# A change to a kernel

A Trainium2 kernel in raw Bass. Each change is traced through the code before it is run; then its result is given, and at the end why.

## The inputs

From the reference program:

~~~python
D_MODEL = 1024
BATCH = 1
SEQ = 256
DEPTH = 2
GRID_W = 64
CTX_LEN = 256
EPS = 1e-6
ROPE_THETA = 10000.0
Q_BLOCK = 128
D_MIX = D_MODEL
DA_HEADS = 4
DA_QK = 32
DA_V = 2 * DA_QK
DA_WIDTH = DA_HEADS * DA_V
DA_IN = 2 * DA_HEADS * 2 * DA_QK + DA_HEADS * DA_V
SSD_HEADS = 8
SSD_P = 64
SSD_INNER = SSD_HEADS * SSD_P
SSD_GROUPS = 2
SSD_STATE = 64
SSD_CONV = 3
SSD_CHUNK = 128
SSD_CONV_DIM = SSD_INNER + 2 * SSD_GROUPS * SSD_STATE
SSD_IN = SSD_INNER + SSD_CONV_DIM + 2 * SSD_HEADS
MLA_HEADS = 4
MLA_Q_RANK = 256
MLA_KV_RANK = 128
MLA_NOPE = 64
MLA_ROPE = 32
MLA_V = 64
MLA_WIDTH = MLA_HEADS * MLA_V
MLA_IN = MLA_Q_RANK + MLA_KV_RANK + MLA_ROPE
MLA_SCALE = (MLA_NOPE + MLA_ROPE) ** -0.5
IN_WIDTH = DA_IN + SSD_IN + MLA_IN
N_EXPERTS = 16
N_GROUPS = 4
TOP_K = 2
D_EXPERT = 512
kernel_name = 'hybrid_dit_diffattn_ssd_mla_moe'
~~~

The reference program's inputs, by name, type and shape:

~~~text
x: float32 [1, 256, 1024]
c: float32 [1, 1024]
ctx: float32 [1, 256, 1024]
c_ctx: float32 [1024]
norm_mix_g: float32 [2, 1024]
norm_ffn_g: float32 [2, 1024]
w_mod: float32 [2, 1024, 6144]
b_mod: float32 [2, 6144]
w_in: float32 [2, 1024, 2480]
w_out: float32 [2, 1024, 1024]
da_lambda: float32 [2, 4, 32]
da_subln_g: float32 [2, 64]
ssd_conv_w: float32 [2, 3, 768]
ssd_conv_b: float32 [2, 768]
ssd_dt_bias: float32 [2, 2, 8]
ssd_a_log: float32 [2, 2, 8]
ssd_d: float32 [2, 8]
ssd_norm_g: float32 [2, 512]
mla_q_norm_g: float32 [2, 256]
mla_kv_norm_g: float32 [2, 128]
mla_w_uq: float32 [2, 256, 384]
mla_w_ukv: float32 [2, 128, 512]
router_w: float32 [1024, 16]
router_bias: float32 [16]
exp_w_gate: float32 [2, 16, 1024, 512]
exp_w_up: float32 [2, 16, 1024, 512]
exp_w_down: float32 [2, 16, 512, 1024]
final_norm_g: float32 [1024]
~~~

## The kernel

This version passes the check below. Parts that the changes do not touch are left out, as marked.

~~~python
import math
from contextlib import ExitStack
import numpy as np
import concourse.bass as bass
from concourse import mybir
ALU = mybir.AluOpType
ACT = mybir.ActivationFunctionType
F32 = mybir.dt.float32
I32 = mybir.dt.int32
AX = mybir.AxisListType
P = 128
DM = 1024
# ... lines 13 to 16 left out
DEPTH = 2
GRID_W = 64
EPS = 1e-6
DA_H, DA_QK, DA_V = 4, 32, 64
# ... lines 21 to 29 left out
V_BMOD, V_GMIX, V_GFFN, V_CONVW, V_CONVB, V_QG, V_KVG, V_FING, V_SSDG, V_SUBG, V_CCTX, V_C, NVEC = (
    0, 48, 56, 64, 82, 88, 90, 91, 99, 103, 104, 112, 120)
B_DTB, B_ALOG, B_D, B_LAM, B_RB, NB = 0, 16, 32, 40, 168, 184
C_ID, C_MF, C_MB, C_ROT, C_COS, C_SIN, C_MROT, C_MCOS, C_MSIN, C_PE, C_PG, C_IOTA, C_TOK, NCONST = (
    0, 128, 256, 384, 512, 768, 1024, 1152, 1408, 1664, 1680, 1684, 1812, 1816)
RING = 4
SLOT = 4096
PER_EXPERT = 3
GROUP = 4
GATHERS = 4
# ... lines 40 to 45 stand in the diff
    c = np.zeros((P, NCONST), np.float32)
    i = np.arange(P)
    c[:, C_ID:C_ID + P] = np.eye(P)
    c[:, C_MF:C_MF + P] = i[:, None] <= i[None, :]
    c[:, C_MB:C_MB + P] = i[:, None] >= i[None, :]
    half = DA_QK // 2
    for m in range(P):
        if m % DA_QK < half:
# ... lines 54 to 75 left out
def lam_init(layer):
    return 0.8 - 0.6 * math.exp(-0.3 * layer)
def attention_units(layer):
    return [(kind, t, hh, NCTX if P * t < NCTX else T)
            for t in range(0 if layer == 0 else NCTX // P, TT) for kind in ("da", "ml") for hh in range(DA_H)]
def state_steps(layer):
    return [(0, 0, 1), (1, 1, 0), (0, 1, 2), (1, 0, 3), (0, 2, 3), (1, 3, 2)]
def chunk_place(kind, n):
    if kind == 2:
# ... lines 85 to 90 stand in the diff
    def by(self, instruction):
        instruction.then_inc(self.sem, 1)
        self.n += 1
        return self.n
def hybrid_dit_kernel(nc, consts, x, c, ctx, c_ctx, norm_mix_g, norm_ffn_g, w_mod, b_mod, w_in, w_out, da_lambda,
                      da_subln_g, ssd_conv_w, ssd_conv_b, ssd_dt_bias, ssd_a_log, ssd_d, ssd_norm_g, mla_q_norm_g,
                      mla_kv_norm_g, mla_w_uq, mla_w_ukv, router_w, router_bias, exp_w_gate, exp_w_up, exp_w_down,
                      final_norm_g, out):
    with ExitStack() as stack:
        def sb(name, *shape, dtype=F32):
            return stack.enter_context(nc.sbuf_tensor(name, list(shape), dtype))
        sems = {}
        def S(name, layer=None):
            key = name if layer is None else f"{name}_{layer}"
            if key not in sems:
                sems[key] = stack.enter_context(nc.semaphore(key))
            return sems[key]
        FIRST_T = [0, 2]
# ... lines 109 to 116 left out
        vec = sb("vec", P, DEPTH, NVEC)
# ... lines 118 to 122 left out
        wuq = sb("wuq", P, 2, DA_H * HD)
# ... lines 124 to 126 left out
        small = sb("small", P, 64)
# ... lines 128 to 138 left out
        def take(n, where=None):
            a = at[0] if where is None else where
            if where is None:
                at[0] += n
            return arena[:, a:a + n]
        xbc = take(6 * T).rearrange("p (m t) -> p m t", t=T)
        v_da = take(TT * 256).rearrange("p (t n) -> p t n", n=256)
        z = take(TT * 512).rearrange("p (t n) -> p t n", n=512)
        qk = take(4 * T).rearrange("p (m t) -> p m t", t=T)
        qm = take(4 * T).rearrange("p (h t) -> p h t", t=T)
        km = take(4 * T).rearrange("p (h t) -> p h t", t=T)
        v_ml = take(TT * 256).rearrange("p (t n) -> p t n", n=256)
        b_tok = take(TT * P).rearrange("p (t n) -> p t n", n=P)
        state = take(2 * TT * 256).rearrange("p (d t n) -> p d t n", d=2, n=256)
        tmp_at = at[0]
        ew = take(2 * 1024).rearrange("p (d h i) -> p d h i", d=2, i=P)
        xdt = take(2 * 512).rearrange("p (d n) -> p d n", d=2)
        gm = take(512).rearrange("p (d g i) -> p d g i", d=2, i=P)
        y_acc = take(512)
        y_two = take(512)
# ... lines 159 to 169 stand in the diff
        rope_tmp = take(256, tmp_at + 8 * T)
        assert tmp_at + 8 * T + 256 <= 21760
        y_tok = take(TT * DM, 0).rearrange("p (t n) -> p t n", n=DM)
        y_tok2 = take(TT * DM, TT * DM).rearrange("p (t n) -> p t n", n=DM)
        moe_at = 2 * TT * DM
        x_slots = take(GATHERS * DM, 0).rearrange("p (b n) -> p b n", b=GATHERS)
        x_t = take(2 * DM, moe_at + 2 * DM).rearrange("p (b k s) -> p b k s", b=2, s=P)
        y_slots = take(2 * DM, moe_at + 4 * DM).rearrange("p (b n) -> p b n", b=2)
        onehot = take(GROUP * TT * P, moe_at + 6 * DM).rearrange("p (b s) -> p b s", s=P)
        silu_g = take(DE, moe_at + 8 * DM)
        hid = take(DE, moe_at + 8 * DM + DE)
        hid_t = take(DE, moe_at + 9 * DM).rearrange("p (f s) -> p f s", s=P)
        u_tok = y_tok2
        vecrows = take(DEPTH * P, moe_at).rearrange("p (l n) -> p l n", l=DEPTH)
        tok = y_tok
        u_rows = [nc.dram_tensor(f"u_rows{l}", (T - P * FIRST_T[l], DM), F32, kind="Internal").ap() for l in range(DEPTH)]
        y_rows = [nc.dram_tensor(f"y_rows{l}", (2 * T, DM), F32, kind="Internal").ap() for l in range(DEPTH)]
        ps = stack.enter_context(nc.psum_tensor("ps", [P, 8, 512], F32))
# ... lines 188 to 195 left out
        after = [("in", 1, n, 0) for n in ("x", "bcv", "dtm", "qk", "z")] + [("out", 1, n, 0) for n in range(2)]
# ... lines 197 to 204 left out
        def landed_count(i):
            start = second if i >= second else 0
            return 16 * sum(2 if j in pairs else 1 for j in range(start, i + 1) if j % RING == i % RING)
# ... lines 208 to 211 left out
        units0 = len(attention_units(0))
        entry = {}
        released = {}
        filled, evacuated = S("bank_filled"), S("bank_evacuated")
        vec_loads, bcast_loads = [], []
        for l in range(DEPTH):
# ... lines 218 to 231 left out
            for a in range(2):
                vec_loads.append((vecrows[V_SUBG:V_SUBG + 1, l, 64 * a:64 * a + 64],
# ... lines 234 to 241 left out
        def alone(engine):
            engine.sem_inc(S("carriers"), 1)
        @block.tensor
        def _(pe):
# ... lines 246 to 249 left out
            def open_bank(name):
                i = len(entry)
                entry[name] = i
                if i >= 2:
                    pe.wait_ge(evacuated, i - 1)
                return ps[:, i % 2, :]
            def close_bank(last):
                last.then_inc(filled, 1)
            def read_back(name):
                pe.wait_ge(evacuated, entry[name] + 1)
            def tr(dst, src):
                n = src.shape[0]
                return nc.tensor.transpose(dst, src, ident[0:n, 0:n])
# ... lines 263 to 368 left out
            def rotate(l):
                for m in range(4):
                    read_back(f"qk{l}{m}")
                    bank = open_bank(f"qkrot{l}{m}")
                    close_bank(nc.tensor.matmul(bank[:, 0:NLAT], cst[:, C_ROT:C_ROT + P], qk[:, m, NCTX:T],
                                                start=True, stop=True))
                for hh in range(DA_H):
                    read_back(f"qm{l}{hh}")
                    bank = open_bank(f"qmrot{l}{hh}")
                    close_bank(nc.tensor.matmul(bank[0:HD, 0:NLAT], cst[0:HD, C_MROT:C_MROT + HD],
                                                qm[0:HD, hh, NCTX:T], start=True, stop=True))
                read_back(f"kr{l}")
                bank = open_bank(f"krrot{l}")
                close_bank(nc.tensor.matmul(bank[NOPE:HD, 0:NLAT],
                                            cst[NOPE:HD, C_ROT + NOPE:C_ROT + HD], km[NOPE:HD, 0, NCTX:T],
                                            start=True, stop=True))
            def scan(l):
                first = FIRST_T[l]
                pe.wait_ge(S("xbc_ready"), 6 * l + 6)
                spare(1)
                for t in range(TT):
                    bank = open_bank(f"xs{l}{t}")
                    for m in range(4):
                        last = tr(bank[:, P * m:P * m + P], xbc[:, m, P * t:P * t + P])
                    close_bank(last)
                bank = open_bank(f"btok{l}")
                for t in range(TT):
                    last = tr(bank[:, P * t:P * t + P], xbc[:, 4, P * t:P * t + P])
                close_bank(last)
                spare(1)
                pe.wait_ge(S("da_ready"), l + 1)
                bank = open_bank(f"cum{l}")
# ... lines 401 to 403 left out
                close_bank(nc.tensor.matmul(bank[:, 64:128], ones[:, :], sc[:, 2, :], start=True, stop=True))
                read_back(f"btok{l}")
                spare(2)
                for n, (d, t, _) in enumerate(state_steps(l)):
                    pe.wait_ge(S("xde_ready", l), n + 1)
                    bank = open_bank(f"state{l}{n}")
# ... lines 410 to 412 left out
                    close_bank(last)
                    spare(1)
                for i, t in enumerate(range(first, TT)):
                    for g in range(2):
                        bank = open_bank(f"cb{l}{t}{g}")
# ... lines 418 to 420 left out
                        close_bank(last)
                    for d in range(2):
# ... lines 423 to 426 left out
                        for b in range(2):
                            last = nc.tensor.matmul(ps[:, 2 + b, :], ones[:, :],
# ... lines 429 to 436 left out
                    for d in range(2):
                        pe.wait_ge(S("w_ready", l), 2 * i + d + 1)
                        for hh in range(SSD_H):
                            last = nc.tensor.matmul(ps[:, 4, 64 * hh:64 * hh + 64], ew[:, d, hh, :],
                                                    xdt[:, d, 64 * hh:64 * hh + 64], start=(d == 0 and hh == 0),
                                                    stop=(d == 1 and hh == 7), skip_group_check=True)
                        for g in range(2):
                            r = slice(64 * g, 64 * g + 64)
                            last = nc.tensor.matmul(ps[:, 5 + g, 256 * d:256 * d + 256], xbc[r, 5, P * t:P * t + P],
# ... lines 446 to 449 left out
                    spare(1)
                y_transposes(l, TT - 1, TT - first)
            def y_transposes(l, t, count):
                pe.wait_ge(S("y_normed", l), count)
                bank = open_bank(f"yT{l}{t}")
                for m in range(4):
                    last = tr(bank[:, P * m:P * m + P], y_acc[:, P * m:P * m + P])
# ... lines 457 to 469 stand in the diff
                            for m in range(2):
                                r = slice(r0 + 32 * m, r0 + 32 * m + 32)
                                last = nc.tensor.matmul(ps[:, pair + m, 0:nk], qk[r, hh // 2, P * t:P * t + P],
                                                        qk[r, 2 + hh // 2, 0:nk], start=True, stop=True)
                        else:
# ... lines 475 to 518 stand in the diff
                        name = f"mix{l}{4 * n + m}"
                        bank = open_bank(name)
                        for k in range(KT):
                            last = nc.tensor.matmul(bank[:, 0:T - c0], w[:, k, P * m:P * m + P], u[:, k, c0:T],
                                                    start=(k == 0), stop=(k == KT - 1))
                        close_bank(last)
                    free_chunk(("out", l, n, 0), name)
            def router(l):
                bank = open_bank(f"logits{l}")
                for i, t in enumerate(range(FIRST_T[l], TT)):
# ... lines 529 to 533 left out
                close_bank(last)
            def to_rows(l):
                for t in range(FIRST_T[l], TT):
                    for half in range(2):
                        bank = open_bank(f"ut{l}{t}{half}")
                        for m in range(4):
                            last = tr(bank[:, P * m:P * m + P], u[:, 4 * half + m, P * t:P * t + P])
                        close_bank(last)
            def places(l):
                tiles = range(FIRST_T[l], TT)
                pe.wait_ge(S("chosen_ready"), l + 1)
                bank = open_bank(f"places{l}")
                chosen = rt[:, 11, :, :]
                for t in tiles:
                    for t2 in range(FIRST_T[l], t):
                        nc.tensor.matmul(bank[:, NE * t:NE * t + NE], ones[:, :], chosen[:, t2, :],
                                         start=(t2 == FIRST_T[l]), stop=False)
                    nc.tensor.matmul(bank[:, NE * t:NE * t + NE], tri[0], chosen[:, t, :],
                                     start=(t == FIRST_T[l]), stop=True)
                for t in tiles:
                    last = nc.tensor.matmul(bank[:, NE * TT:NE * TT + NE], ones[:, :], chosen[:, t, :],
                                            start=(t == FIRST_T[l]), stop=(t == TT - 1))
                close_bank(last)
            def experts(l):
                base, tiles = moe_base[l], range(FIRST_T[l], TT)
# ... lines 559 to 561 left out
                with pe.Fori(0, n_more + 1) as p:
                    with pe.Fori(0, NE // GROUP) as q:
                        for j in range(GROUP):
                            for i, t in enumerate(tiles):
                                k = j * nt + i
                                pe.wait_ge(S("onehot_ready", l), p * (NE * nt) + q * (GROUP * nt) + (k + 1))
                                last = nc.tensor.matmul(ps[:, 4, 3 * j:3 * j + 3], onehot[:, k, :],
# ... lines 569 to 578 left out
                    def turn_x(q, n, half):
# ... lines 580 to 584 left out
                        for m in range(4):
                            k = 4 * half + m
                            last = tr(ps[:, 4, P * m:P * m + P], x_slots[:, n % GATHERS, P * k:P * k + P])
                        last.then_inc(S("x_turned", l), 1)
                    def project_up(q, n, kind):
# ... lines 590 to 592 left out
                        for k in range(KT):
                            last = nc.tensor.matmul(ps[:, 2 * (n % 2) + kind, :], x_t[:, n % 2, k, :], w[:, k, :],
# ... lines 595 to 681 left out
        def _(dve):
            step = Tally(S("vector_step"))
            read = Tally(evacuated)
            def link(ins):
                dve.wait_ge(step.sem, step.by(ins))
            def claim(name):
                assert read.n == entry[name], (name, read.n, entry[name])
                dve.wait_ge(filled, read.n + 1)
                return ps[:, read.n % 2, :]
            def emptied(ins):
                read.by(ins)
            def own_read():
                dve.wait_ge(read.sem, read.n)
            v = nc.vector
            tt, ts, stt = v.tensor_tensor, v.tensor_scalar, v.scalar_tensor_tensor
            def modulation(part):
                l, g, kk = part
                group = DEPTH_GROUPS * l + g
                if kk == 3:
                    dve.wait_ge(S("mod_chunk_used"), 4 * group + 4)
                    v.tensor_copy(modrow[:, :], ps[:, MOD_BANK, :]).then_inc(S("modrow_ready"), 1)
# ... lines 703 to 705 left out
                tt(mod[:, l, 16 * g:16 * g + 16, :].rearrange("p (j s) c -> p j s c", s=4),
                   ps[:, MOD_BANK, :].rearrange("p (s j r) -> p j s r", s=4, j=4)[:, :, :, 0:2],
                   vec[:, l, 16 * g:16 * g + 16].rearrange("p (j s) -> p j s", s=4).unsqueeze(3)
                   .to_broadcast([P, 4, 4, 2]), ALU.add).then_inc(S("mod_placed"), 1)
# ... lines 710 to 776 left out
            def rotate(l):
# ... lines 778 to 784 left out
                v.tensor_copy(km[NOPE:HD, 1:4, :], km[NOPE:HD, 0:1, :].to_broadcast([ROPE, 3, T])).then_inc(
                    S("roped"), 1)
            def scan(l):
                first = FIRST_T[l]
                spare(1)
                stt(sc[:, 1, :], sc[:, 0, :], -1.0, sc[:, 0, :], ALU.mult, ALU.max).then_inc(S("dt_abs"), 1)
                dve.wait_ge(S("dt_exp"), 2 * l + 1)
                ts(sc[:, 3, :], sc[:, 2, :], 1.0, None, ALU.add).then_inc(S("dt_u"), 1)
# ... lines 793 to 804 left out
                stt(sc[:, 2, 32:64].rearrange("p (t h) -> p t h", t=TT),
                    sc[:, 1, 32:64].rearrange("p (t h) -> p t h", t=TT), -1.0,
                    sc[:, 7, 8:16].unsqueeze(1).to_broadcast([P, TT, SSD_H]), ALU.mult,
                    ALU.mult).then_inc(S("da_ready"), 1)
                for t in range(TT):
                    emptied(v.tensor_copy(xbc[:, 0:4, P * t:P * t + P],
                                          claim(f"xs{l}{t}").rearrange("p (m n) -> p m n", n=P)))
                emptied(v.tensor_copy(b_tok, claim(f"btok{l}").rearrange("p (t n) -> p t n", n=P)))
                spare(1)
                bank = claim(f"cum{l}")
                emptied(v.tensor_copy(sc[:, 8:10, :], bank[:, 0:128].rearrange("p (a n) -> p a n", n=64)))
                own_read()
# ... lines 817 to 824 left out
                for n, (d, t, nxt) in enumerate(state_steps(l)):
                    bank = claim(f"state{l}{n}")
                    for g in range(2):
                        r = slice(64 * g, 64 * g + 64)
                        dec = sc[r, 4, 32 * d + 8 * t + 4 * g:32 * d + 8 * t + 4 * g + 4]
                        last = tt(state[r, d, nxt, :].rearrange("p (h n) -> p h n", n=64),
                                  state[r, d, t, :].rearrange("p (h n) -> p h n", n=64),
                                  dec.unsqueeze(2).to_broadcast([64, 4, 64]), ALU.mult)
                    link(last)
                    emptied(tt(state[:, d, nxt, :], state[:, d, nxt, :], bank[:, 0:256], ALU.add))
                    spare(1)
                    own_read()
                dve.sem_inc(S("states_done"), 1)
                for i, t in enumerate(range(first, TT)):
                    if i:
                        dve.wait_ge(S("w_ready", l), 2 * i)
                    for g in range(2):
                        bank = claim(f"cb{l}{t}{g}")
                        for d in range(2):
                            last = tt(gm[:, d, g, :], bank[:, 0:P], tri[d], ALU.mult)
                        emptied(last)
                    for d in range(2):
                        n = 2 * i + d
                        dve.wait_ge(S("rows_cast", l), n + 1)
                        for hh in range(SSD_H):
                            last = ts(ew[:, d, hh, :], ps[:, 2 + hh // 4, P * (hh % 4):P * (hh % 4) + P],
# ... lines 851 to 858 left out
                    for d, dst in ((1, y_two), (0, y_acc)):
                        last = tt(dst.rearrange("p (g h n) -> p g h n", g=2, h=4),
                                  ps[:, 5:7, 256 * d:256 * d + 256].rearrange("p g (h n) -> p g h n", h=4),
                                  sc[:, 3, 32 * d + 8 * t:32 * d + 8 * t + 8].rearrange("p (g h) -> p g h", g=2)
                                  .unsqueeze(3).to_broadcast([P, 2, 4, SSD_P]), ALU.mult)
                    link(last)
                    link(tt(y_acc, y_acc, y_two, ALU.add))
                    tt(y_acc, y_acc, ps[:, 4, :], ALU.add).then_inc(S("y_banks_read", l), 1)
# ... lines 867 to 873 left out
                    ts(y_acc, y_acc, small[:, 0:1], None, ALU.mult).then_inc(S("y_normed", l), 1)
                y_turned(l, TT - 1)
            def y_turned(l, t):
                bank = claim(f"yT{l}{t}")
                for m in range(4):
                    last = ts(u[:, 2 + m, P * t:P * t + P], bank[:, P * m:P * m + P],
                              vec[:, l, V_SSDG + m:V_SSDG + m + 1], None, ALU.mult)
                emptied(last)
            def lam(l):
                lv = bcast[:, l, B_LAM:B_LAM + 128].rearrange("p (a b n) -> p a b n", a=2, b=2)
                link(tt(o_sq[:, 0:64].rearrange("p (a n) -> p a n", a=2), lv[:, :, 0, :], lv[:, :, 1, :], ALU.mult))
                v.tensor_reduce(small[:, 4:6], o_sq[:, 0:64].rearrange("p (a n) -> p a n", a=2), AX.X,
                                ALU.add).then_inc(S("lam_sums"), 1)
                dve.wait_ge(S("lam_exp"), l + 1)
                link(tt(small[:, 8:9], small[:, 7:8], small[:, 6:7], ALU.subtract))
                link(ts(small[:, 8:9], small[:, 8:9], lam_init(l), None, ALU.subtract))
            def attention(l):
# ... lines 891 to 897 stand in the diff
                        pair = 2 + 2 * (s % 2)
                        dve.wait_ge(S("scores_done"), units0 * l + s + 1)
# ... lines 900 to 945 stand in the diff
                    bank = claim(f"{name}{l}{m}")
                    off = c0 if name == "mix" else 0
                    for s in range(c0 // NCTX, 2):
                        a = NCTX * s
                        last = stt(h[:, m, a:a + NCTX], bank[:, a - off:a - off + NCTX],
                                   mod[:, l, gate + m, s:s + 1], h[:, m, a:a + NCTX], ALU.mult, ALU.add)
                    emptied(last)
            def router(l):
                f = FIRST_T[l]
# ... lines 955 to 958 left out
                bank = claim(f"logits{l}")[:, 0:TT * NE].rearrange("p (t e) -> p t e", e=NE)[:, f:TT, :]
                emptied(v.tensor_copy(lg, bank))
                for t in range(f, TT):
                    for half in range(2):
                        emptied(v.tensor_copy(u_tok[:, t, 512 * half:512 * half + 512], claim(f"ut{l}{t}{half}")))
                dve.wait_ge(S("logits_exp"), l + 1)
                link(ts(aff, aff, 1.0, None, ALU.add))
                link(v.reciprocal(aff, aff))
                link(tt(sel, aff, bcast[:, l, B_RB:B_RB + NE].unsqueeze(1).to_broadcast([P, n, NE]), ALU.add))
# ... lines 968 to 980 left out
                link(tt(gk, gs, gb.to_broadcast([P, n, 4]), ALU.is_equal))
                link(tt(gk, gk, cst[:, C_PG:C_PG + NG].unsqueeze(1).to_broadcast([P, n, 4]), ALU.mult))
                link(v.tensor_reduce(gb, gk, AX.X, ALU.max))
                link(tt(gk, gk, gb.to_broadcast([P, n, 4]), ALU.is_equal))
                for t in range(n):
                    last = v.tensor_copy(g4(msk)[:, t], gk[:, t, :].unsqueeze(2).to_broadcast([P, NG, 4]))
                link(last)
                link(tt(sm, sel, msk, ALU.mult))
                link(ts(msk, msk, -1.0, 1e30, ALU.add, ALU.mult))
                link(tt(sm, sm, msk, ALU.add))
                for oh in (oh1, oh2):
                    link(v.tensor_reduce(w3[:, :, 0:1], sm, AX.X, ALU.max))
                    link(tt(key, sm, w3[:, :, 0:1].to_broadcast([P, n, NE]), ALU.is_equal))
                    link(tt(key, key, cst[:, C_PE:C_PE + NE].unsqueeze(1).to_broadcast([P, n, NE]), ALU.mult))
                    link(v.tensor_reduce(w3[:, :, 0:1], key, AX.X, ALU.max))
                    link(tt(oh, key, w3[:, :, 0:1].to_broadcast([P, n, NE]), ALU.is_equal))
                    if oh is oh1:
                        link(stt(sm, oh, -2e30, sm, ALU.mult, ALU.add))
# ... lines 999 to 1003 left out
                tok_id = cst[:, C_TOK + f:C_TOK + TT].unsqueeze(2).to_broadcast([P, n, NE])
                vl = vals[:, f:TT, :, :]
                tt(vl[:, :, :, 2], oh1, w3[:, :, 0:1].to_broadcast([P, n, NE]), ALU.mult)
                ts(vl[:, :, :, 0], tok_id, -float(NOWHERE + P * f), None, ALU.add)
                link(ts(key, oh2, float(T), -float(NOWHERE), ALU.mult, ALU.add))
                link(tt(vl[:, :, :, 1], key, tok_id, ALU.add))
                bank = claim(f"places{l}")
                ps_pl = bank[:, 0:TT * NE].rearrange("p (t e) -> p t e", e=NE)[:, f:TT, :]
                link(tt(pos[:, f:TT, :], ps_pl, msk, ALU.mult))
                emptied(v.tensor_reduce(small[:, 24:25], bank[:, NE * TT:NE * TT + NE], AX.X, ALU.max))
                link(ts(pos[:, f:TT, :], pos[:, f:TT, :], -1.0, None, ALU.add))
                own_read()
                link(ts(small[:, 25:26], small[:, 24:25], float(P), None, ALU.is_gt))
                for k in range(2, n):
                    link(stt(small[:, 25:26], small[:, 24:25], float(k * P), small[:, 25:26], ALU.is_gt, ALU.add))
                v.tensor_copy(passes[:, l:l + 1], small[:, 25:26]).then_inc(S("passes_ready"), 1)
            def experts(l):
                tiles = range(FIRST_T[l], TT)
# ... lines 1022 to 1024 left out
                dve.sem_inc(S("y_scaled", l), 1)
                n_more = v.value_load(passes[0:1, l:l + 1], min_val=0, max_val=TT - 1)
                with dve.Fori(0, n_more + 1) as p:
                    dve.wait_ge(S("scatters_ended", l), p * (NE + 1) + 1)
                    alone(dve)
                    with dve.Fori(0, NE // GROUP) as q:
                        for j in range(GROUP):
                            for i, t in enumerate(tiles):
                                ts(onehot[:, j * nt + i, :], iota, pos[:, t, bass.ds(q * GROUP + j, 1)], None,
                                   ALU.is_equal).then_inc(S("onehot_ready", l), 1)
                        dve.wait_ge(S("lists_summed", l), p * (NE // GROUP) + q + 1)
                        sums = ps[:, 4, 0:3 * GROUP].rearrange("p (j c) -> p j c", c=3)
                        here = bass.ds(q * GROUP, GROUP)
                        ts(row_in[:, here], sums[:, :, 0], float(NOWHERE), None, ALU.add)
                        ts(row_out[:, here], sums[:, :, 1], float(NOWHERE), None, ALU.add)
                        v.tensor_copy(gate_list[:, here], sums[:, :, 2]).then_inc(S("lists_ready", l), 1)
                    ts(pos[:, FIRST_T[l]:TT, :], pos[:, FIRST_T[l]:TT, :], -float(P), None,
                       ALU.add).then_inc(S("pos_moved", l), 1)
                    dve.wait_ge(S("pos_moved", l), p + 1)
                    def hidden(q, n):
                        dve.wait_ge(S("silu_done", l), p * NE + q * GROUP + (n + 1))
                        dve.wait_ge(S("up_done", l), p * NE + q * GROUP + (n + 1))
                        tt(hid, silu_g, ps[:, 2 * (n % 2) + 1, :], ALU.mult).then_inc(S("hid_ready", l), 1)
                    def scale(q, n):
                        dve.wait_ge(S("down_done", l), p * NE + q * GROUP + (n + 1))
                        dve.wait_ge(S("scatters_ended", l), p * (NE + 1) + q * GROUP + (n + 1))
                        ts(y_slots[:, n % 2, :].rearrange("p (b n) -> p b n", b=2), ps[:, 6:8, :],
# ... lines 1052 to 1066 left out
            v.memset(small[:, 20:21], EPS)
            link(v.memset(cond[:, :, :], 0.0))
            emptied(v.tensor_copy(vec[:, :, :], claim("vecs")[:, 0:2 * P].rearrange("p (l n) -> p l n", l=2)
                                  [:, :, 0:NVEC]))
            own_read()
            dve.wait_ge(S("cond_exp"), 1)
            link(ts(small[:, 32:48], small[:, 32:48], 1.0, None, ALU.add))
            link(v.reciprocal(small[:, 32:48], small[:, 32:48]))
            tt(cond[:, :, 0:2].rearrange("p k c -> p c k"), vec[:, 0, V_CCTX:V_CCTX + 16].rearrange(
                "p (c k) -> p c k", c=2), small[:, 32:48].rearrange("p (c k) -> p c k", c=2),
               ALU.mult).then_inc(S("cond_ready"), 1)
            for t in range(TT):
                for half in range(2):
                    emptied(v.tensor_copy(h[:, 4 * half:4 * half + 4, P * t:P * t + P],
                                          claim(f"h{t}{half}").rearrange("p (m n) -> p m n", n=P)))
            dve.wait_ge(S("bcast_landed"), 16 * n_bcast_dmas)
            for l in range(DEPTH):
                norm(f"{l}mix", 0)
                if l == 0:
                    spare(5)
                project(l)
                latents_up(l)
# ... lines 1089 to 1095 stand in the diff
                own_read()
                experts(l)
                residual(l, "y", 40)
            norm("final", NCTX)
            for t in (2, 3):
                for half in range(2):
                    emptied(v.tensor_copy(tok[:, t, 512 * half:512 * half + 512], claim(f"out{t}{half}")))
        @block.scalar
        def _(act):
            a = nc.scalar.activation
            step = Tally(S("scalar_step"))
            def link(ins):
                act.wait_ge(step.sem, step.by(ins))
            def wait_evac(name):
                act.wait_ge(evacuated, entry[name] + 1)
            def rsqrt(dst, src, sem, scale=1.0, bias=0.0):
                link(a(dst, src, ACT.Ln, scale=scale, bias=bias))
                a(dst, dst, ACT.Exp, scale=-0.5).then_inc(sem, 1)
            def norm(name, c0, last_entry, gains, shifts):
# ... lines 1115 to 1118 left out
                rsqrt(rstd[:, c0:T], rstd[:, c0:T], S("rstd_ready"))
                if gains is not None:
                    act.wait_ge(S("gain_ready"), gains[0])
                for k in range(KT):
                    act.wait_ge(S("u_scaled"), eights[name] + k + 1)
                    if gains is None:
                        a(u[:, k, c0:T], u[:, k, c0:T], ACT.Identity,
                          scale=vec[:, 0, V_FING + k:V_FING + k + 1]).then_inc(S("u_ready"), 1)
# ... lines 1127 to 1131 left out
            def project(l):
                for m in range(6):
                    act.wait_ge(filled, entry[f"xbc{l}{m}"] + 1)
                    a(xbc[:, m, :], ps[:, entry[f"xbc{l}{m}"] % 2, :], ACT.Identity,
                      scale=vec[:, l, V_CONVW + 6 + m:V_CONVW + 7 + m],
                      bias=vec[:, l, V_CONVB + m:V_CONVB + m + 1]).then_inc(S("conv_mid"), 1)
# ... lines 1138 to 1144 left out
                a(z[:, FIRST_T[l]:TT, :], z[:, FIRST_T[l]:TT, :], ACT.Silu).then_inc(S("z_ready"), 1)
                c0 = P * FIRST_T[l]
                wait_evac(f"cqms{l}")
                rsqrt(r_lat[:, 0, c0:T], r_lat[:, 0, c0:T], S("r_lat_ready"))
                wait_evac(f"ckvms{l}")
                rsqrt(r_lat[:, 1, :], r_lat[:, 1, :], S("r_lat_ready"))
            def scan(l):
                act.wait_ge(S("dt_abs"), l + 1)
                a(sc[:, 2, :], sc[:, 1, :], ACT.Exp, scale=-1.0).then_inc(S("dt_exp"), 1)
                link(a(sc[:, 7, 0:16], bcast[:, l, B_ALOG:B_ALOG + 16], ACT.Exp))
# ... lines 1155 to 1157 left out
                a(sc[:, 3, :], sc[:, 8, :], ACT.Exp)
                a(sc[:, 4, :], sc[:, 9, :], ACT.Exp)
                a(sc[:, 5, :], sc[:, 10, :], ACT.Exp).then_inc(S("decays_ready"), 1)
                for i in range(TT - FIRST_T[l]):
                    for d in range(2):
                        act.wait_ge(S("decay_clamped", l), 2 * i + d + 1)
                        a(ew[:, d, :, :], ew[:, d, :, :], ACT.Exp).then_inc(S("decay_exp", l), 1)
                    act.wait_ge(S("y_gated", l), i + 1)
                    link(a(y_two, y_acc, ACT.Square, accum_out=small[:, 1:2]))
                    rsqrt(small[:, 0:1], small[:, 1:2], S("y_squared", l), 1.0 / SSD_INNER, small[:, 20:21])
            def attention(l):
                units = attention_units(l)
# ... lines 1170 to 1210 stand in the diff
                lg, aff = rt[:, 0, f:TT, :], rt[:, 1, f:TT, :]
                a(aff, lg, ACT.Exp, scale=-1.0).then_inc(S("logits_exp"), 1)
                for t in range(f, TT - 1):
                    wait_evac(f"ut{l}{t}1")
                    act.dma_start(u_rows[l][P * (t - f):P * (t - f) + P, :], u_tok[:, t, :]).then_inc(S("u_stored", l), 16)
                act.wait_ge(S("passes_ready"), l + 1)
                n_more = nc.scalar.value_load(passes[0:1, l:l + 1], min_val=0, max_val=TT - 1)
                with act.Fori(0, n_more + 1) as p:
                    def copy_x(q, n, half):
                        act.wait_ge(S("x_turned", l), p * (2 * NE) + q * (2 * GROUP) + (2 * n + half + 1))
                        nc.scalar.copy(x_t[:, n % 2, 4 * half:4 * half + 4, :],
                                       ps[:, 4, :].rearrange("p (k s) -> p k s", s=P)).then_inc(S("x_t_ready", l), 1)
                    def silu(q, n):
                        act.wait_ge(S("gate_done", l), p * NE + q * GROUP + (n + 1))
                        a(silu_g, ps[:, 2 * (n % 2), :], ACT.Silu).then_inc(S("silu_done", l), 1)
                    def copy_hidden(q, n):
                        act.wait_ge(S("hid_turned", l), p * NE + q * GROUP + (n + 1))
                        nc.scalar.copy(hid_t, ps[:, 5, :].rearrange("p (f s) -> p f s", s=P)).then_inc(
# ... lines 1229 to 1264 left out
            a(small[:, 32:48], vec[:, 0, V_CCTX:V_CCTX + 16], ACT.Exp, scale=-1.0).then_inc(S("cond_exp"), 1)
            gain_count = {(0, 0): 1, (0, 1): 2, (1, 0): 3, (1, 1): 4}
            for l in range(DEPTH):
# ... lines 1268 to 1273 left out
                norm(f"{l}ffn", P * FIRST_T[l], f"mix{l}7", (gain_count[(l, 1)], gain[:, l, 1]), mod[:, l, 24:32, :])
# ... lines 1275 to 1277 left out
        def _(pool):
            g = nc.gpsimd
            def hb(ap):
                return ap.unsqueeze(2).to_broadcast([P, SSD_H, SSD_P])
            def xs(t):
                return xbc[:, 0:4, P * t:P * t + P].rearrange("p m (a n) -> p m a n", a=2)
            def xb(ap):
                return ap.rearrange("p (m a) -> p m a", a=2).unsqueeze(3).to_broadcast([P, 4, 2, SSD_P])
            def experts(l):
                pool.sem_inc(S("scatters_ended", l), 1)
                pool.wait_ge(evacuated, entry[f"ut{l}{TT - 1}1"] + 1)
                g.dma_start(u_rows[l][P * (TT - 1 - FIRST_T[l]):P * (TT - FIRST_T[l]), :],
# ... lines 1290 to 1292 left out
                pool.wait_ge(S("u_stored", l), 16 * (TT - FIRST_T[l] - 1))
                pool.wait_ge(S("scattered", l), 16)
                with pool.Fori(0, n_more + 1) as p:
                    def gather(q, n):
# ... lines 1297 to 1305 left out
                        g.indirect_dma_start(x_slots[:, n % GATHERS, :], None, u_rows[l],
                                             bass.IndirectOffsetOnAxis(ap=row_in_now[:, k:k + 1], axis=0),
                                             bounds_check=P * (TT - FIRST_T[l]) - 1, oob_is_err=False).then_inc(
                            S(f"gathered{n % GATHERS}", l), 16)
                    def scatter(q, n):
# ... lines 1311 to 1317 left out
                        pool.sem_inc(S("scatters_ended", l), 1)
# ... lines 1319 to 1332 left out
                    pool.sem_inc(S("scatters_ended", l), 1)
                pool.sem_inc(S("all_scattered", l), 1)
            for l in range(DEPTH):
                first = FIRST_T[l]
                pool.wait_ge(S("to_end_ready"), l + 1)
                for n, (d, t, _) in enumerate(state_steps(l)):
                    if n >= 2:
                        pool.wait_ge(filled, entry[f"state{l}{n - 2}"] + 1)
# ... lines 1341 to 1343 left out
                for i, t in enumerate(range(first, TT)):
# ... lines 1345 to 1350 left out
                    for d in range(2):
                        if i == 0:
                            pool.wait_ge(filled, entry[f"state{l}{len(state_steps(l)) - 1}"] + 1)
# ... lines 1354 to 1359 left out
                    pool.wait_ge(evacuated, entry[f"cb{l}{t}1"] + 1)
                    for d in range(2):
                        pool.wait_ge(S("decay_exp", l), 2 * i + d + 1)
                        for gg in range(2):
                            part = ew[:, d, 4 * gg:4 * gg + 4, :]
# ... lines 1365 to 1369 left out
        def _(sp):
# ... lines 1371 to 1438 left out
            for t in (2, 3):
                for half in range(2):
                    sp.wait_ge(evacuated, entry[f"out{t}{half}"] + 1)
# ... lines 1442 to 1462 left out
~~~

## The check

Each version is built for the chip and then run in the instruction-level simulator with its race detector on. The run must end, and the outputs must be finite and agree with the reference within bounds. A version can fail by a data race, a semaphore race, a deadlock, NaN or inf, wrong values, a read of memory that it has not written, or a refusal by the build. The simulator fills memory that was never written with NaN and refuses most reads of bytes that still belong to an earlier tile.

## Change 1, to the kernel above

~~~diff
--- before.py
+++ after.py
@@ -40,6 +40,7 @@
 MOD_BANK = 7
 DEPTH_GROUPS = 3
 MOD_PARTS = [(l, g, kk) for l in range(DEPTH) for g in range(DEPTH_GROUPS) for kk in range(5)]
+LAG_OUT, LAG_NORM, LAG_TURN, LAG_PLACE = 7, 8, 9, 10
 STEPS = NE // GROUP - 1
 NOWHERE = 4096
 def shape_constants():
@@ -85,6 +86,9 @@
         return PER_EXPERT * n + 4 if n < NE - 1 else PER_EXPERT * NE - 1
     return kind if n == 0 else PER_EXPERT * n - 1 + kind
 CHUNK_AT = {chunk_place(kind, n): (kind, n) for kind in range(3) for n in range(NE)}
+def head_part(s, lag):
+    g, rest = divmod(s - lag, DA_H)
+    return g if rest == 0 and g >= 0 else None
 class Tally:
     def __init__(self, sem):
         self.sem, self.n = sem, 0
@@ -159,11 +163,11 @@
         y_skip = take(512)
         sc = take(64 * 12).rearrange("p (k n) -> p k n", n=64)
         assert at[0] <= 21760, at[0]
-        probs = take(2048, tmp_at).rearrange("p (b m k) -> p b m k", b=2, m=2)
-        probs_t = take(1024, tmp_at + 2048).rearrange("p (b k q) -> p b k q", b=2, q=P)
-        stats = take(4 * 64, tmp_at + 3072).rearrange("p (s u m) -> p s u m", s=4, m=2)
-        o_sb = take(512, tmp_at + 3328).rearrange("p (k n) -> p k n", n=256)
-        o_sq = take(256, tmp_at + 3840)
+        probs = take(3072, tmp_at).rearrange("p (b m k) -> p b m k", b=3, m=2)
+        probs_t = take(1024, tmp_at + 3072).rearrange("p (b k q) -> p b k q", b=2, q=P)
+        stats = take(4 * 64, tmp_at + 4096).rearrange("p (s u m) -> p s u m", s=4, m=2)
+        o_sb = take(512, tmp_at + 4352).rearrange("p (k n) -> p k n", n=256)
+        o_sq = take(256, tmp_at + 4864)
         latent = take(3 * T, tmp_at).rearrange("p (m t) -> p m t", t=T)
         latent_sq = take(3 * T, tmp_at + 3 * T).rearrange("p (m t) -> p m t", t=T)
         r_lat = take(2 * T, tmp_at + 6 * T).rearrange("p (m t) -> p m t", t=T)
@@ -457,13 +461,14 @@
                 close_bank(last)
             def attention(l):
                 units = attention_units(l)
+                before, groups_before = units0 * l, units0 // DA_H * l
                 pe.wait_ge(S("roped"), l + 1)
-                groups = 0
-                for s in range(len(units) + 2):
+                pe.wait_ge(evacuated, len(entry))
+                for s in range(len(units) - DA_H + LAG_TURN + 1):
                     if s < len(units):
                         kind, t, hh, nk = units[s]
                         if s >= 2:
-                            pe.wait_ge(S("exp_done"), units0 * l + s - 1)
+                            pe.wait_ge(S("exp_done"), before + s - 1)
                         pair = 2 + 2 * (s % 2)
                         if kind == "da":
                             r0 = 64 * (hh % 2)
@@ -475,44 +480,41 @@
                             last = nc.tensor.matmul(ps[:, pair, 0:nk], qm[0:HD, hh, P * t:P * t + P],
                                                     km[0:HD, hh, 0:nk], start=True, stop=True)
                         last.then_inc(S("scores_done"), 1)
-                    if 1 <= s <= len(units):
-                        n = s - 1
+                    n = s - 2
+                    if 0 <= n < len(units):
                         kind, t, hh, nk = units[n]
                         if kind == "da":
-                            pe.wait_ge(S("mixed"), units0 // 2 * l + sum(1 for x in units[:n + 1] if x[0] == "da"))
+                            pe.wait_ge(S("mixed"), before // 2 + sum(1 for x in units[:n + 1] if x[0] == "da"))
                         else:
-                            pe.wait_ge(S("exp_done"), units0 * l + n + 1)
+                            pe.wait_ge(S("exp_done"), before + n + 1)
                         if n >= 2:
-                            pe.wait_ge(S("probs_t_ready"), units0 * l + n - 1)
+                            pe.wait_ge(S("probs_t_ready"), before + n - 1)
                         for k in range(nk // P):
-                            last = tr(ps[:, 6 + n % 2, P * k:P * k + P], probs[:, n % 2, 0, P * k:P * k + P])
+                            last = tr(ps[:, 6 + n % 2, P * k:P * k + P], probs[:, n % 3, 0, P * k:P * k + P])
                         last.then_inc(S("probs_turned"), 1)
-                    if s >= 2:
-                        n = s - 2
+                    n = s - 3
+                    if 0 <= n < len(units):
                         kind, t, hh, nk = units[n]
-                        if hh == 0:
-                            o_bank = open_bank(f"o{kind}{l}{t}")
-                        pe.wait_ge(S("probs_t_ready"), units0 * l + n + 1)
+                        g = n // DA_H
+                        if hh == 0 and g >= 2:
+                            pe.wait_ge(S("o_placed"), groups_before + g - 1)
+                        pe.wait_ge(S("probs_t_ready"), before + n + 1)
                         v = v_da if kind == "da" else v_ml
                         for k in range(nk // P):
-                            last = nc.tensor.matmul(o_bank[:, 64 * hh:64 * hh + 64], probs_t[:, n % 2, k, :],
+                            last = nc.tensor.matmul(ps[:, g % 2, 64 * hh:64 * hh + 64], probs_t[:, n % 2, k, :],
                                                     v[:, k, 64 * hh:64 * hh + 64], start=(k == 0),
                                                     stop=(k == nk // P - 1))
-                        if hh == DA_H - 1:
-                            close_bank(last)
-                            groups += 1
-                            head_out(l, kind, t, groups)
-                        else:
-                            last.then_inc(S("heads_done"), 1)
-            def head_out(l, kind, t, count):
-                pe.wait_ge(S("o_ready"), units0 // 4 * l + count)
-                bank = open_bank(f"oT{kind}{l}{t}")
-                for m in range(2):
-                    last = tr(bank[:, P * m:P * m + P], o_sb[:, kind == "ml", P * m:P * m + P])
-                close_bank(last)
+                        last.then_inc(S("heads_done"), 1)
+                    g = head_part(s, LAG_TURN)
+                    if g is not None:
+                        pe.wait_ge(S("o_ready"), groups_before + g + 1)
+                        for m in range(2):
+                            last = tr(ps[:, g % 2, 256 + P * m:256 + P * m + P],
+                                      o_sb[:, units[DA_H * g][0] == "ml", P * m:P * m + P])
+                        last.then_inc(S("o_turned"), 1)
             def out_projection(l):
                 c0 = P * FIRST_T[l]
-                pe.wait_ge(evacuated, len(entry))
+                pe.wait_ge(S("o_placed"), (units0 * l + len(attention_units(l))) // DA_H)
                 for n in range(2):
                     w = wait_chunk(("out", l, n, 0)).rearrange("p (k n) -> p k n", n=512)
                     for m in range(4):
@@ -891,7 +893,7 @@
                 units = attention_units(l)
                 mx, nb, rs, rr = (stats[:, s] for s in range(4))
                 lam(l)
-                for s in range(len(units) + 1):
+                for s in range(len(units) - DA_H + LAG_PLACE + 1):
                     if s < len(units):
                         kind, t, hh, nk = units[s]
                         nm = 2 if kind == "da" else 1
@@ -900,46 +902,51 @@
                         link(v.tensor_reduce(mx[:, s, 0:nm], ps[:, pair:pair + nm, 0:nk], AX.X, ALU.max))
                         ts(nb[:, s, 0:nm], mx[:, s, 0:nm], -(DA_SCALE if kind == "da" else MLA_SCALE), None,
                            ALU.mult).then_inc(S("max_ready"), 1)
-                    if s >= 1:
-                        n = s - 1
+                    n = s - 1
+                    if 0 <= n < len(units):
                         kind, t, hh, nk = units[n]
                         dve.wait_ge(S("exp_done"), units0 * l + n + 1)
                         if kind == "da":
                             link(v.reciprocal(rr[:, n, :], rs[:, n, :]))
                             link(tt(rr[:, n, 1:2], rr[:, n, 1:2], small[:, 8:9], ALU.mult))
-                            link(ts(probs[:, n % 2, 1, 0:nk], probs[:, n % 2, 1, 0:nk], rr[:, n, 1:2], None, ALU.mult))
-                            stt(probs[:, n % 2, 0, 0:nk], probs[:, n % 2, 0, 0:nk], rr[:, n, 0:1],
-                                probs[:, n % 2, 1, 0:nk], ALU.mult, ALU.add).then_inc(S("mixed"), 1)
+                            link(ts(probs[:, n % 3, 1, 0:nk], probs[:, n % 3, 1, 0:nk], rr[:, n, 1:2], None, ALU.mult))
+                            stt(probs[:, n % 3, 0, 0:nk], probs[:, n % 3, 0, 0:nk], rr[:, n, 0:1],
+                                probs[:, n % 3, 1, 0:nk], ALU.mult, ALU.add).then_inc(S("mixed"), 1)
                         else:
                             link(v.reciprocal(rr[:, n, 0:1], rs[:, n, 0:1]))
-                        if n % 4 == 0 and n >= 4:
-                            head_out(l, n - 4)
-                head_out(l, len(units) - 4)
-            def head_out(l, n0):
-                kind, t, _, _ = attention_units(l)[n0]
-                bank = claim(f"o{kind}{l}{t}")[:, 0:256].rearrange("p (h n) -> p h n", n=DA_V)
+                    for lag, part in ((LAG_OUT, take_out), (LAG_NORM, norm_out), (LAG_PLACE, place_out)):
+                        g = head_part(s, lag)
+                        if g is not None and DA_H * g < len(units):
+                            part(l, g)
+            def take_out(l, g):
+                kind = attention_units(l)[DA_H * g][0]
+                dve.wait_ge(S("heads_done"), units0 * l + DA_H * (g + 1))
+                bank = ps[:, g % 2, 0:256].rearrange("p (h n) -> p h n", n=DA_V)
                 ob = o_sb[:, int(kind == "ml"), :].rearrange("p (h n) -> p h n", n=DA_V)
                 if kind == "ml":
-                    emptied(tt(ob, bank, stats[:, 3, n0:n0 + 4, 0:1].to_broadcast([P, DA_H, DA_V]), ALU.mult))
-                    own_read()
-                    dve.sem_inc(S("o_ready"), 1)
+                    tt(ob, bank, stats[:, 3, DA_H * g:DA_H * g + 4, 0:1].to_broadcast([P, DA_H, DA_V]),
+                       ALU.mult).then_inc(S("o_ready"), 1)
                 else:
-                    emptied(v.tensor_copy(ob, bank))
-                    own_read()
+                    link(v.tensor_copy(ob, bank))
                     sq = o_sq.rearrange("p (h n) -> p h n", n=DA_V)
                     link(tt(sq, ob, ob, ALU.mult))
                     v.tensor_reduce(small[:, 12:16], sq, AX.X, ALU.add).then_inc(S("o_squared"), 1)
+            def norm_out(l, g):
+                kind, t, _, _ = attention_units(l)[DA_H * g]
+                if kind == "da":
+                    ob = o_sb[:, 0, :].rearrange("p (h n) -> p h n", n=DA_V)
                     dve.wait_ge(S("o_rstd"), units0 // 8 * l + t - FIRST_T[l] + 1)
                     tt(ob, ob, small[:, 12:16].unsqueeze(2).to_broadcast([P, DA_H, DA_V]),
                        ALU.mult).then_inc(S("o_ready"), 1)
-                bank = claim(f"oT{kind}{l}{t}")
-                for m in range(2):
-                    if kind == "da":
-                        last = ts(u[:, m, P * t:P * t + P], bank[:, P * m:P * m + P], vec[:, l, V_SUBG:V_SUBG + 1],
-                                  1.0 - lam_init(l), ALU.mult, ALU.mult)
-                    else:
-                        last = v.tensor_copy(u[:, 6 + m, P * t:P * t + P], bank[:, P * m:P * m + P])
-                emptied(last)
+            def place_out(l, g):
+                kind, t, _, _ = attention_units(l)[DA_H * g]
+                dve.wait_ge(S("o_turned"), units0 // DA_H * l + g + 1)
+                bank = ps[:, g % 2, 256:512].rearrange("p (m n) -> p m n", n=P)
+                if kind == "da":
+                    ts(u[:, 0:2, P * t:P * t + P], bank, vec[:, l, V_SUBG:V_SUBG + 1], 1.0 - lam_init(l), ALU.mult,
+                       ALU.mult).then_inc(S("o_placed"), 1)
+                else:
+                    v.tensor_copy(u[:, 6:8, P * t:P * t + P], bank).then_inc(S("o_placed"), 1)
             def residual(l, name, gate):
                 c0 = P * FIRST_T[l]
                 for m in range(KT):
@@ -1089,7 +1096,6 @@
                 rotate(l)
                 scan(l)
                 attention(l)
-                own_read()
                 residual(l, "mix", 16)
                 norm(f"{l}ffn", P * FIRST_T[l])
                 router(l)
@@ -1170,41 +1176,32 @@
                 mx, nb, rs, rr = (stats[:, s] for s in range(4))
                 act.wait_ge(S("lam_sums"), l + 1)
                 a(small[:, 6:8], small[:, 4:6], ACT.Exp).then_inc(S("lam_exp"), 1)
-                for s in range(len(units) + 1):
+                for s in range(len(units) - DA_H + LAG_OUT + 1):
                     if s < len(units):
                         kind, t, hh, nk = units[s]
                         nm = 2 if kind == "da" else 1
                         act.wait_ge(S("max_ready"), units0 * l + s + 1)
-                        if s >= 2:
-                            act.wait_ge(S("probs_turned"), units0 * l + s - 1)
+                        if s >= 3:
+                            act.wait_ge(S("probs_turned"), units0 * l + s - 2)
                         for m in range(nm):
-                            last = a(probs[:, s % 2, m, 0:nk], ps[:, 2 + 2 * (s % 2) + m, 0:nk], ACT.Exp,
+                            last = a(probs[:, s % 3, m, 0:nk], ps[:, 2 + 2 * (s % 2) + m, 0:nk], ACT.Exp,
                                      scale=DA_SCALE if kind == "da" else MLA_SCALE, bias=nb[:, s, m:m + 1],
                                      accum_out=rs[:, s, m:m + 1])
                         last.then_inc(S("exp_done"), 1)
-                    if s >= 1:
-                        n = s - 1
+                    n = s - 2
+                    if 0 <= n < len(units):
                         nk = units[n][3]
                         act.wait_ge(S("probs_turned"), units0 * l + n + 1)
                         if n >= 2:
-                            wait_heads(l, n - 2)
+                            act.wait_ge(S("heads_done"), units0 * l + n - 1)
                         nc.scalar.copy(probs_t[:, n % 2, 0:nk // P, :],
                                        ps[:, 6 + n % 2, 0:nk].rearrange("p (k q) -> p k q", q=P)).then_inc(
                             S("probs_t_ready"), 1)
-                        if n % 4 == 0 and n >= 4:
-                            head_rstd(l, n - 4)
-                head_rstd(l, len(units) - 4)
-            def head_rstd(l, n0):
-                kind, t, _, _ = attention_units(l)[n0]
-                if kind == "da":
-                    act.wait_ge(S("o_squared"), units0 // 8 * l + t - FIRST_T[l] + 1)
-                    rsqrt(small[:, 12:16], small[:, 12:16], S("o_rstd"), 1.0 / DA_V, small[:, 20:21])
-            def wait_heads(l, n):
-                kind, t, hh, _ = attention_units(l)[n]
-                if hh == DA_H - 1:
-                    act.wait_ge(filled, entry[f"o{kind}{l}{t}"] + 1)
-                else:
-                    act.wait_ge(S("heads_done"), 3 * units0 // 4 * l + 3 * (n // 4) + hh + 1)
+                    g = head_part(s, LAG_OUT)
+                    if g is not None and units[DA_H * g][0] == "da":
+                        t = units[DA_H * g][1]
+                        act.wait_ge(S("o_squared"), units0 // 8 * l + t - FIRST_T[l] + 1)
+                        rsqrt(small[:, 12:16], small[:, 12:16], S("o_rstd"), 1.0 / DA_V, small[:, 20:21])
             def experts(l):
                 f = FIRST_T[l]
                 wait_evac(f"logits{l}")
~~~

### Trace

1. Hunks in order.
- Constants `LAG_OUT, LAG_NORM, LAG_TURN, LAG_PLACE = 7, 8, 9, 10` and `head_part`.
- Arena: `probs` grows to three slots (3072); `probs_t`, `stats`, `o_sb`, `o_sq` move up by 1024.
- Tensor queue `attention`: one wait on `evacuated`, transposes at lag 2, the probs-times-v product at lag 3 into `ps[:, g % 2, 0:256]`, head transposes at lag 9 into columns 256:512 of that bank. New semaphores `o_placed` and `o_turned`; `heads_done` now counts every unit.
- `out_projection` waits on `o_placed`.
- Vector queue: `take_out`, `norm_out`, `place_out`; the `own_read()` after `attention(l)` goes.
- Scalar queue: probs slot `s % 3`, copy at lag 2, rsqrt at lag 7.

2. Space. `o_sq` ends at tmp_at+4864+256 = tmp_at+5120. The temporaries from `ew` to `sc` take 2048+1024+512+512+512+512 (`y_skip`)+768 = 5888, if no other take hides in the unseen lines, and `assert at[0] <= 21760` covers them. Also tmp_at+8T+256 with T = 512 is tmp_at+4352 <= 21760. What does the new range overlay? `sc` sits at tmp_at+5120 on that sum, so `o_sq` ends exactly where `sc` begins. `y_acc` is at tmp_at+3072 to 3584, `y_two` to 4096, and `y_skip` 4096 to 4608 or near it. So `probs_t` now covers `y_acc` and `y_two`, while `stats` and part of `o_sb` cover `y_skip`, and `o_sb` and `o_sq` cover the rest up to 5120.

3. Who still uses those bytes when attention begins? `y_acc` is read by the last y transposes on the tensor queue, whose bank `yT` is evacuated by `y_turned` on the vector queue. Scalar's first write of `probs_t` follows `probs_turned`, which follows the tensor queue's own later work, and that begins with `pe.wait_ge(evacuated, len(entry))`. `y_skip` is presumably written by the pool and read by the vector queue before `y_normed`; vector then writes `stats` after `y_turned`. The scalar write of `rs` follows `max_ready`. `probs` slot 2 covers 2048 to 3072, which is `xdt` and `gm`. `xdt` was read by the bank-4 matmuls, whose completion vector met before `y_banks_read`; `gm` was read by the pool before `w_ready`, which those matmuls waited for. Scalar's slot-2 write follows `max_ready` of unit 2. These orders hold.

4. Old tenants of the arena after attention: `x_slots`, `y_tok` and the like start at 0 and moe_at = 4096. tmp_at is 6T+1024+2048+2048+2048+1024+512+2048 = 3072+10752 = 13824, and moe_at+9·DM+512 = 13824. These end at tmp_at, so the growth above tmp_at meets no expert buffer.

5. Layer 0 to layer 1: `latent` (tmp_at to +1536), `latent_sq`, `r_lat` (+3072 to 4096) and `rope_tmp` (+4096 to 4352) are written in the next layer, after the expert phase. Before attention of the same layer, `rope_tmp` is last read by vector's `rotate`, ahead of `roped`. Closed.

6. Tensor loop, first trips. Layer 0 has 4 tiles × 2 kinds × 4 heads = 32 units, so units0 = 32 and 8 groups. The loop is `range(32-4+9+1)` = 38, s = 0..37. Scores run at s ≤ 31, transposes at n = s-2 ≤ 31 by s = 33, products at n = s-3 ≤ 31 by s = 34. Head transposes at s = 9+4g: g = 0 at 9, g = 7 at 37. `head_part(37, 9)`: divmod(28, 4) = (7, 0). In the middle, s = 13 gives g = 1, and no g beyond 7 arises. Layer 1 has 16 units, `range(22)`, last s = 21, g = 3.

7. Vector loop: `range(32-4+10+1)` = 39, s to 38; `take_out` at 7+4g ends at 35, and s = 39 is outside, so no extra g there. `norm_out` at 8+4g ends at 36, place at 10+4g ends at 38 with g = 7. The guard `DA_H * g < len(units)` handles stray groups. Scalar: `range(36)`, s to 35; g = 7 at 35. For scalar the index `units[DA_H * g]` stays at 28.

8. Could the queues lock? At s = 7 vector: max of unit 7 needs `scores_done` 8, whose tensor trip s = 7 waits `exp_done` 6; mixed of unit 6 needs `exp_done` 7, which scalar emits at its trip 6 after `probs_turned` 4 (unit 3, tensor trip 5). `take_out(0)` waits `heads_done` 4, that is unit 3, tensor trip 6. In that trip the tensor queue first does scores 6 (exp_done 5), transposes of unit 4 (mixed 5, done in vector trip 5) and product 3 (probs_t_ready 4, scalar trip 5, after `probs_turned` 4). All lie earlier than vector trip 7. `o_squared` comes out of vector trip 7; scalar trip 7 waits for it after `exp_done` 8 and the copy of unit 5 (tensor trip 7, needing mixed 6, vector trip 6). Vector trip 8 needs `scores_done` 9, tensor trip 8, needing `exp_done` 7; then `exp_done` 8, already issued; then `o_rstd`, scalar trip 7. Tensor trip 9 waits `o_ready` 1, vector trip 8. Vector trip 10 waits `o_turned` 1, tensor trip 9. No circle.

9. Group g = 2 on the tensor queue: n = 8, s = 11, waits `o_placed` ≥ 1, which vector trip 10 supplies. Vector trip 10 needs tensor trips up to 10 only. Last: g = 7 starts at s = 31, waits `o_placed` 6, g = 5 placed at vector trip 30. Sound.

10. `o_ready` order: "ml" groups emit in `take_out`, "da" in `norm_out`. Groups alternate da, ml, with trips 8 (g0), 11 (g1), 16 (g2), 19 (g3). The order is monotone and all increments come from the vector queue. g = 1 transposes at s = 13 wait for 2.

11. Reuse of `o_sb[:, 0]`: `take_out(2)` at vector trip 15 overwrites what the g = 0 transposes at tensor trip 9 read; vector has waited `o_turned` 1 at trip 10. `small[:, 12:16]`: the reduce at trip 15 follows vector's read at trip 8, same queue, and the scalar rsqrt was waited through `o_rstd`. Does anything order vector's read of `small` at trip 8 with its write at trip 15? The reading instruction itself raises `o_ready` to 1, which the tensor queue waits for before the g = 0 transposes, and vector has waited for their `o_turned` 1 at trip 10. `norm_out` writes `ob` in place after `link` on the copy, closed by that link.

12. PSUM banks, a harder question. Bank 0 carries g = 0 products, then its transposes, while vector reads. Vector's `take_out(0)` reads bank 0 at trip 7. Between units 3 and 8 the tensor queue writes bank 1 (g = 1: units 4 to 7, s = 7..10). The g = 0 transposes at s = 9 write bank 0 columns 256:512, after `o_ready` 1, which follows the read. `place_out(0)` reads bank 0 at trip 10; the next tensor write of bank 0 is n = 8, behind `o_placed` 1. For g = 1: products end at s = 10, `take_out(1)` reads bank 1 at trip 11 after `heads_done` 8, transposes at s = 13 behind `o_ready` 2, place at 14, next bank-1 write at n = 12, s = 15, behind `o_placed` 2. No two engines meet on a bank.

13. `has_written`: each head's product starts with `start=(k == 0)`, clearing the bank's bits, yet each head finishes its own chain before the next opens, and g's transposes start after all its products. The interleaved bank is the other one. Data is kept, as the Trainium skill's PSUM page says first_mm clears bits, not data.

14. Rotating `open_bank` also uses banks 0 and 1. `pe.wait_ge(evacuated, len(entry))` runs before any attention product, with yT of the last tile as the last entry, and vector's claims all precede. Afterwards `mix` opens banks 0 and 1 by `i % 2`, behind `o_placed` = 8 for layer 0 and (32+16)/4 = 12 for layer 1. The removed claims and opens match: `claim` asserts `read.n == entry[name]`, both sides lost "o" and "oT" entries. Bank 7, 6: transposes still go by n % 2.
`open_bank` for mix waits `evacuated` i-1, already met.

15. Removed `own_read()` after attention: vector waited for its own evacuations so later `h` or `u` work would be ordered; residual's `stt` reads `mod`, `h` and the bank, none written by `place_out`. `u` is read by the tensor queue behind `o_placed`. norm's later write of `u` follows those matmuls through the mix banks. As a semaphore, `o_placed` completion also covers earlier vector placements only from one queue, in FIFO order.

16. Probs slots: scalar writes slot s % 3 at s = 3 after `probs_turned` 1, which completes unit 0's transpose; vector's mix of unit 0 preceded that. For "ml" units vector leaves probs alone. At the da-to-ml border, unit 4 in slot 1 had unit 1 ("da", both maps); `probs_turned` 2 covers it. Map 1 of slot 1 is next written at unit 10 (10 % 3 = 1): last read by vector's mix of unit 1. Fine. Layer 1's first writes, with s < 3, lie behind the expert phase.

17. Score pair banks: scores of s write pair 2 + 2(s % 2) after `exp_done` s-1, that is unit s-2; vector's max of that unit came before `max_ready`. Turn banks 6, 7: tensor waits `probs_t_ready` n-1 for n ≥ 2; units n-2 was copied. `probs_t` slot: scalar at n ≥ 2 waits `heads_done` n-1, so unit n-2's product is complete. The base `units0 * l` matches one increment per unit: 32 in layer 0. `before // 2` = 16 "da" units per layer 0. Right. Layer-0 leftovers on banks 2 to 6 from scan are read by vector before `y_normed`, behind which `yT` sits.

18. Operand legality: `place_out` reads `bank` as [128, 2, 128] from one PSUM tensor into `u[:, 0:2, ...]`, matching shape, one PSUM input. The per-partition scalar is `vec` in SBUF; the other is an immediate. `take_out` has a PSUM input and a broadcast of `rr` in SBUF. `rr` for ml: `link` on the reciprocal of unit 4g+3. At trip 7+4g the mix part handles n = 6+4g, beyond 4g+3. It precedes. Stats index: s = 3, u up to 31 of 32 (4·64 = 4·32·2).

19. `lam` uses `o_sq` as scratch at the start of layer attention, columns tmp_at+4864 to +4928, once part of `y_skip` or the end of `z`-side scratch. In the sum of step 2, that region was +4608 to 5120 for `y_skip`. If `y_skip` is written by the pool, vector's use of it in the gating precedes on the vector queue. The pool's later write for the next layer comes after far later waits. `y_two`, +3584 to 4096 on the sum, is written by scalar's Square before `y_squared`, itself before `y_normed`; `probs_t` is scalar's own later write.

20. The one doubt is semaphore reading: waits on `o_placed`, `o_turned`, `heads_done` each have one incrementing queue and never clear in the printed lines. Riskiest new access is the g = 2 product overwriting bank 0, closed by `pe.wait_ge(S("o_placed"), groups_before + g - 1)`; layer 1 uses groups_before = 8, so its g = 2 waits 9, matching 8+1. `o_squared` in layer 1: units0//8 = 4, t - 2 + 1 = 1, so 5, right. The number of semaphores grows by two, well short of a visible limit. No fault is found; the forecast is that the version passes.

Verdict before the run: it passes the check (chance of passing: 85 in 100).

### Result

The version passed the check.

## Why change 1 passed

A near version failed with a data race:

~~~text
PsumBankConflict: PSUM bank conflict (core 0): PE WRITE(ps) and the earlier DVE READ(ps) both use PSUM bank 0, partitions 0-31, and nothing orders them: the earlier instruction is DVE instruction #331 and engine PE is only synchronized with DVE instructions through #330.
[cut]
~~~

From that version to this one:

~~~diff
--- before.py
+++ after.py
@@ -498,5 +498,5 @@
                         g = n // DA_H
                         if hh == 0 and g >= 2:
-                            pe.wait_ge(S("o_ready"), groups_before + g - 1)
+                            pe.wait_ge(S("o_placed"), groups_before + g - 1)
                         pe.wait_ge(S("probs_t_ready"), before + n + 1)
                         v = v_da if kind == "da" else v_ml
@@ -509,6 +509,4 @@
                     if g is not None:
                         pe.wait_ge(S("o_ready"), groups_before + g + 1)
-                        if g >= 2:
-                            pe.wait_ge(S("o_placed"), groups_before + g - 1)
                         for m in range(2):
                             last = tr(ps[:, g % 2, 256 + P * m:256 + P * m + P],
~~~

The weak place is PSUM bank `g % 2`, shared by groups g and g+2. Vector reads it twice: `take_out` takes columns 0:256, and `place_out` takes columns 256:512 three trips later. Group 2 starts at n = 8, tensor trip 11. Group 0 is placed in vector trip 10.

`if hh == 0 and g >= 2: pe.wait_ge(S("o_placed"), groups_before + g - 1)` waits for 1 there, an increment carried by the `place_out` instruction itself, so the last read of bank 0 is finished before the first new product.

The near version waited on `o_ready` 1 at that point, already met before the trip-9 transposes; its `o_placed` wait stood only ahead of the later transposes, trip 17 for group 2. Nothing then ordered the products after `place_out`. The message agrees: a PE write against an earlier DVE read of bank 0, with PE synchronized only through #330. Instruction #331 is likely group 0's `place_out`; the message prints no line.

Disjoint columns do not help: the PSUM skill page has collisions go by bank and quadrant. Nor is there a cycle, since group 0's placement needs tensor trips only through 10.

On a chip. No chip run of this version is shown, and a pass in the simulator leaves that open.

The trace in hindsight. Step 12, with step 9, decided it. The message confirms the bank risk it named.

False:
- Step 2, "`y_acc` is at tmp_at+3072 to 3584", "`y_two` to 4096", "`y_skip` 4096 to 4608": each lies 512 higher, `gm` holding 3072 to 3584. So "`probs_t` now covers `y_acc` and `y_two`" is false too: it covers `gm` and `y_acc`, `stats` lies on `y_two`, and `o_sb` on `y_two` and `y_skip`. Step 19 repeats "+3584 to 4096" for `y_two`.
- Step 3, "which is `xdt` and `gm`": slot 2 is `xdt` alone.
- Step 4, "13824" and "moe_at = 4096": tmp_at is 15872 if the arena starts at 0, moe_at 8192. So "These end at tmp_at" is false: the expert buffers run on over probs slots 0 and 1, and the last, `hid_t`, ends at 17920, exactly where slot 2 begins.
- Step 8, "mixed of unit 6", "mixed 5", "mixed 6": units 4 to 7 are "ml", gated by `exp_done`.
- Step 14, "already met": this holds for the first two mix banks only; from the third on, `open_bank` waits for vector's `residual` to empty an earlier mix bank.

Steps 3 and 19 guessed at left-out pool lines; the pass settles these overlays in simulation.

To carry over. When a PSUM bank is rotated by hand and read twice per group, make its next writer wait on the semaphore raised by the last read, and check the first trip that reuses the bank.
